# A change to a kernel

A Trainium2 kernel in Tile for eight cores. Each change is traced through the code before it is run; then its result is given, and at the end why.

## The inputs

From the reference program:

~~~python
D_MODEL = 1024
BATCH = 1
SEQ = 256
DEPTH = 2
N_META = 16
BLOCK_Q = 128
HEAD_DIM = 128
FOX_HEADS = 4
SB_HEADS = 4
FOX_WIDTH = FOX_HEADS * HEAD_DIM
SB_WIDTH = SB_HEADS * HEAD_DIM
LRU_WIDTH = 512
LRU_BLOCKS = 8
LRU_BLOCK_DIM = LRU_WIDTH // LRU_BLOCKS
LRU_C = 8.0
CONV_WIDTH = 4
N_BRANCH = 3
D_FF = 2816
N_EXPERTS = 8
TOP_K = 2
D_FF_EXPERT = 3584
N_DENSE = (DEPTH + 1) // 2
N_MOE = DEPTH // 2
RMS_EPS = 1e-6
NEG = -1e30
SPLIT_SIZES = (3 * FOX_WIDTH, FOX_HEADS, 3 * SB_WIDTH, LRU_WIDTH, LRU_WIDTH, N_BRANCH * D_MODEL)
IN_COLS = 3 * FOX_WIDTH + FOX_HEADS + 3 * SB_WIDTH + 2 * LRU_WIDTH + N_BRANCH * D_MODEL
kernel_name = 'hybrid_fox_stickbreak_rglru_moe'
_drawn_inputs = setup_float32
def setup_float32(seed: int = 0) -> dict:
    key = jax.random.key(0)
    ks = iter(jax.random.split(key, 40))
    f32 = jnp.float32
    def nrm(shape, scale):
        return jax.random.normal(next(ks), shape, f32) * scale
    u = jax.random.uniform(next(ks), (DEPTH, LRU_WIDTH), f32, 0.9, 0.999)
    a_base = u ** (1.0 / LRU_C)
    lru_lambda = jnp.log(a_base) - jnp.log1p(-a_base)
    return {
        'x': nrm((BATCH, SEQ, D_MODEL), 1.0),
        'meta_tokens': nrm((N_META, D_MODEL), 1.0),
        'g_mix': 1.0 + nrm((DEPTH, D_MODEL), 0.02),
        'w_in': nrm((DEPTH, D_MODEL, IN_COLS), D_MODEL ** -0.5),
        'b_forget': 3.0 + nrm((DEPTH, FOX_HEADS), 0.5),
        'b_gate': nrm((DEPTH, N_BRANCH * D_MODEL), 0.02),
        'conv_w': nrm((DEPTH, CONV_WIDTH, LRU_WIDTH), CONV_WIDTH ** -0.5),
        'conv_b': nrm((DEPTH, LRU_WIDTH), 0.02),
        'lru_wa': nrm((DEPTH, LRU_BLOCKS, LRU_BLOCK_DIM, LRU_BLOCK_DIM), LRU_BLOCK_DIM ** -0.5),
        'lru_ba': nrm((DEPTH, LRU_WIDTH), 0.02),
        'lru_wx': nrm((DEPTH, LRU_BLOCKS, LRU_BLOCK_DIM, LRU_BLOCK_DIM), LRU_BLOCK_DIM ** -0.5),
        'lru_bx': nrm((DEPTH, LRU_WIDTH), 0.02),
        'lru_lambda': lru_lambda,
        'w_fox_o': nrm((DEPTH, FOX_WIDTH, D_MODEL), FOX_WIDTH ** -0.5),
        'w_sb_o': nrm((DEPTH, SB_WIDTH, D_MODEL), SB_WIDTH ** -0.5),
        'w_lru_o': nrm((DEPTH, LRU_WIDTH, D_MODEL), LRU_WIDTH ** -0.5),
        'w_out': nrm((DEPTH, D_MODEL, D_MODEL), D_MODEL ** -0.5),
        'g_ffn': 1.0 + nrm((DEPTH, D_MODEL), 0.02),
        'ffn_w_gate': nrm((N_DENSE, D_MODEL, D_FF), D_MODEL ** -0.5),
        'ffn_w_up': nrm((N_DENSE, D_MODEL, D_FF), D_MODEL ** -0.5),
        'ffn_w_down': nrm((N_DENSE, D_FF, D_MODEL), D_FF ** -0.5),
        'router_w': nrm((N_MOE, D_MODEL, N_EXPERTS), D_MODEL ** -0.5),
        'moe_w_gate': nrm((N_MOE, N_EXPERTS, D_MODEL, D_FF_EXPERT), D_MODEL ** -0.5),
        'moe_w_up': nrm((N_MOE, N_EXPERTS, D_MODEL, D_FF_EXPERT), D_MODEL ** -0.5),
        'moe_w_down': nrm((N_MOE, N_EXPERTS, D_FF_EXPERT, D_MODEL), D_FF_EXPERT ** -0.5),
        'g_final': 1.0 + nrm((D_MODEL,), 0.02),
    }
def setup_float32(seed=0):
    import zlib
    import numpy as np
    out = dict(_drawn_inputs(seed))
    spreads = {}
    factors = {'b_gate': 2.87, 'lru_ba': 12.923, 'lru_bx': 7.556, 'g_final': 7.935}
    for name, (base, spread) in spreads.items():
        noise = np.random.default_rng([zlib.crc32(name.encode()), seed]).standard_normal(out[name].shape)
        drawn = base * np.exp(spread * noise) if base else spread * noise
        out[name] = __import__('jax').numpy.asarray(drawn.astype(out[name].dtype))
    for name, factor in factors.items():
        out[name] = (out[name] * factor).astype(out[name].dtype)
    return out
def setup_inputs():
    return {k: jnp.asarray(v).astype(jnp.bfloat16) for k, v in setup_float32(0).items()}
~~~

## The kernel

This version passes the check below. Parts that the changes do not touch are left out, as marked.

~~~python
import numpy as np
import concourse.bass as bass
from concourse import mybir
from contextlib import ExitStack
BF = mybir.dt.bfloat16
HF = mybir.dt.float16
F32 = mybir.dt.float32
U32 = mybir.dt.uint32
I32 = mybir.dt.int32
A = mybir.AluOpType
AF = mybir.ActivationFunctionType
AX = mybir.AxisListType
ALL = ("core_a", "core_b", "hbm")
L = 272
NEG = -1e30
EPS = 1e-6
CAP = 96
SCALE = 128 ** -0.5
GELU_C = 0.7978845608028654
LNEXP_SET = 6
SILU_SET = 18
CH = ((0, 128), (1, 128), (2, 16))
def input_shard_spec():
    return {
        "x": (None, None, ALL),
# ... lines 26 to 46 left out
def kernel(tc, ins, outs):
    nc = tc.nc
    V, S, T, P, D = nc.vector, nc.scalar, nc.tensor, nc.gpsimd, nc.sync
    mm = T.matmul
    E = mybir.EngineType
    pid = nc.partition_id()
# ... lines 53 to 65 left out
    bk_t = nc.inline_tensor((same / 1024).astype(np.float32), name="bk_tab")
    def load_table(i):
        S.add_instruction(mybir.InstLoadActFuncSet(
            name=nc.get_next_instruction_name(), engine=E.Activation, ins=[], outs=[], act_func_set_id=i))
    es = ExitStack()
    with es:
        es.enter_context(nc.allow_non_contiguous_dma(reason="small parameter loads"))
        wp = es.enter_context(tc.tile_pool(name="wp", bufs=1))
        cp = es.enter_context(tc.tile_pool(name="cp", bufs=1))
        bp = es.enter_context(tc.tile_pool(name="bp", bufs=1))
        ps = es.enter_context(tc.tile_pool(name="ps", bufs=1, space=bass.MemoryType.PSUM))
        es.enter_context(tc.manual_schedule(engines={E.PE, E.Activation, E.DVE, E.Pool, E.SP}))
        def psa(shape=(128, 512), dt=F32):
            return ps.tile(list(shape), dt, name="psa", tag="a", bufs=4)
        def psb(shape=(128, 512), dt=F32):
            return ps.tile(list(shape), dt, name="psb", tag="b", bufs=2)
        def psc(shape=(128, 512), dt=F32):
            return ps.tile(list(shape), dt, name="psc", tag="c", bufs=2)
        def warm(us):
            t = psb()
            for _ in range(round(us / 0.213)):
                mm(t[:, 0:256], onesb[:], onesb[:].unsqueeze(1).to_broadcast([128, 2, 128]), start=True, stop=True)
        def wslot(tag):
            return wp.tile([128, 12288], BF, name="w" + tag, tag=tag)
        stream = []
        def push(cost, fn):
            stream.append((cost, fn))
        def release(us, after=None):
            first = True
            while stream and us > 0:
                cost, fn = stream.pop(0)
                us -= cost
                d = fn()
                if first and after is not None:
                    tc.add_manual_dep(
                        d.ins, after.ins.name,
                        mybir.DependencyInfo(mybir.DependencyClass.Sync, mybir.DependencyReason.DATA),
                        reason="weight stream pacing")
                first = False
        HG = bp.tile([128, 8, L], HF, name="HG")
        RW = bp.tile([8, 384], HF, name="RW")
        OB = bp.tile([128, 8, L], HF, name="OB")
        LB = bp.tile([64, 8, L], HF, name="LB")
        MB = bp.tile([128, 8, L], HF, name="MB")
        HT = HG[:, :, 0:256].rearrange("p r (t f) -> p r t f", t=2)
        ST = bp.tile([128, 8, 18], F32, name="STB")
        slotD = wp.tile([128, 12288], BF, name="wD", tag="D")
        ACTB = slotD[:, 0:3 * 8 * L].bitcast(HF).rearrange("p (j r t) -> p j r t", j=3, r=8)
        xt = cp.tile([128, 3, 128], BF, name="xt")
        x = ins["x"]
        D.dma_start(out=xt[16:128, 0, :], in_=x[0, 0:112, :])
        S.dma_start(out=xt[0:16, 0, :], in_=ins["meta_tokens"][:, :])
        D.dma_start(out=xt[:, 1, :], in_=x[0, 112:240, :])
        S.dma_start(out=xt[0:16, 2, :], in_=x[0, 240:256, :])
        pc = cp.tile([128, 8], F32, name="pc")
        gm = cp.tile([128, 2], BF, name="gm")
        gf = cp.tile([128, 2], BF, name="gf")
        S.dma_start(out=gm[:], in_=ins["g_mix"].rearrange("l p -> p l"))
        cwb = cp.tile([64, 2, 4], BF, name="cwb")
        pb = cp.tile([128, 3, 2], BF, name="pb")
        wab = cp.tile([64, 2, 2, 64], BF, name="wab")
        bgb = cp.tile([128, 2, 3], BF, name="bgb")
        bfb = cp.tile([1, 2], BF, name="bfb")
        isF, isS, pidc, rowc, negS, mF, mS = (pc[:, i:i + 1] for i in range(7))
        def load_mix(l, tag):
            w = wslot(tag)
            wi = ins["w_in"]
            def part(cost, off, n, dst, c0=0):
                push(cost, lambda: D.dma_start(
                    out=dst[:, :, c0:c0 + n],
                    in_=wi[l, :, bass.ds(off, n)].rearrange("(k p) c -> p k c", p=128)))
# ... lines 137 to 146 left out
            r["f"] = w[:, 10240:10248].rearrange("p (k c) -> p k c", k=8)
            part(0.45, pid % 4 + 1536, 1, r["f"])
            part(0.73, pid * 64 + 3076, 64, r["l"])
            part(0.73, pid * 64 + 3588, 64, r["l"], 64)
            part(1.46, hbase, 128, r["q"])
            part(1.46, hbase + 512, 128, r["k"])
            part(1.46, hbase + 1024, 128, r["v"])
            for b in range(3):
                part(1.46, pid * 128 + (4100 + 1024 * b), 128, r["g"][b])
            push(0.73, lambda: D.dma_start(out=r["lo"], in_=ins["w_lru_o"][l].rearrange("(k p) c -> p k c", p=64)))
            push(0.73, lambda: D.dma_start(out=r["fo"], in_=ins["w_fox_o"][l].rearrange("(k p) c -> p k c", p=128)))
            push(0.73, lambda: D.dma_start(out=r["so"], in_=ins["w_sb_o"][l].rearrange("(k p) c -> p k c", p=128)))
            push(1.46, lambda: D.dma_start(out=r["wo"], in_=ins["w_out"][l].rearrange("(k p) c -> p k c", p=128)))
            return r
        def load_moe(j, tag):
            w = wslot(tag)
            r = (
# ... lines 164 to 167 left out
            for i, n in ((0, "moe_w_gate"), (1, "moe_w_up")):
                for h in range(2):
                    push(1.58, lambda i=i, n=n, h=h: D.dma_start(
                        out=r[i][:, 4 * h:4 * h + 4, :],
                        in_=ins[n][0, 0, 512 * h:512 * h + 512, 512 * j:512 * j + 512].rearrange("(k p) c -> p k c", p=128)))
            for h in range(2):
                push(1.58, lambda h=h: D.dma_start(
                    out=r[2][:, 2 * h:2 * h + 2, :],
                    in_=ins["moe_w_down"][0, 0, 512 * j + 256 * h:512 * j + 256 * h + 256, :].rearrange("(a p) c -> p a c", p=128)))
            return r
        W = {0: load_mix(0, "A")}
# ... lines 179 to 181 left out
        fd = wB[:, 5632:8704].rearrange("p (r j c) -> p r j c", r=8, j=3)
        push(2.2, lambda: D.dma_start(out=fg, in_=ins["ffn_w_gate"][0].rearrange("(k p) c -> p k c", p=128)))
        push(2.2, lambda: D.dma_start(out=fu, in_=ins["ffn_w_up"][0].rearrange("(k p) c -> p k c", p=128)))
        fdsrc = ins["ffn_w_down"][0].rearrange("(r q) c -> r q c", r=8)
        for j, n in CH[0:2] + ((2, 96),):
            push(1.3, lambda j=j, n=n: D.dma_start(
                out=fd[0:n, :, j, :], in_=fdsrc[:, 128 * j:128 * j + n, :].rearrange("r p c -> p r c")))
        W[1] = load_mix(1, "C")
        G = [load_moe(0, "g0"), load_moe(1, "g1")]
        release(1.9)
        for i, n in enumerate(("lru_wa", "lru_wx")):
            D.dma_start(out=wab[:, :, i, :], in_=ins[n].rearrange("l o i j -> i (l o) j"))
        D.dma_start(out=pb[0:64, 2, :], in_=ins["lru_lambda"].rearrange("l c -> c l"))
        S.dma_start(out=pc[:], in_=percore_t[bass.ds(pid, 1), :, :].rearrange("o p c -> p (o c)"))
        S.dma_start(out=bfb[:], in_=ins["b_forget"][:, bass.ds(pid % 4, 1)].rearrange("l o -> o l"))
        S.dma_start(out=cwb[:], in_=ins["conv_w"].rearrange("l j c -> c l j"))
        def small_loads():
            for a, n, i in ((0, "conv_b", 0), (64, "conv_b", 0), (0, "lru_ba", 1), (64, "lru_bx", 1)):
                D.dma_start(out=pb[a:a + 64, i, :], in_=ins[n].rearrange("l c -> c l"))
        def late_loads():
            for l in range(2):
                D.dma_start(out=bgb[:, l, :], in_=ins["b_gate"][l].rearrange("(b c p) -> p b c", b=3, p=128)[:, :, bass.ds(pid, 1)].rearrange("p b c -> p (b c)"))
            D.dma_start(out=gf[:], in_=ins["g_ffn"][:, bass.ds(pid * 128, 128)].rearrange("l p -> p l"))
        onesb = cp.tile([128, 128], BF, name="onesb")
        P.memset(onesb[:], 1.0)
        identb = cp.tile([128, 128], BF, name="identb")
        P.affine_select(out=identb[:], in_=onesb[:], pattern=[[-1, 128]], compare_op=A.is_equal, fill=0.0, base=0, channel_multiplier=1)
        onesf = cp.tile([128, 128], F32, name="onesf")
        P.memset(onesf[:], 1.0)
        onecol = onesf[:, 0:1]
        epsc = cp.tile([128, 1], F32, name="epsc")
        P.memset(epsc[:], EPS)
        rnb = cp.tile([8, 128], BF, name="rnb")
        P.memset(rnb[:], 1.0)
        P.memset(RW[:], 0.0)
        zerob = cp.tile([128, 128], BF, name="zerob")
        P.memset(zerob[:], 0.0)
        gmf = cp.tile([128, 2], F32, name="gmf")
        V.tensor_copy(out=gmf[:], in_=gm[:])
        hT = bp.tile([128, L], F32, name="hT")
        hps = psa([128, L], BF)
        T.transpose(hps[:, 0:128], xt[:, 0, :], identb[:])
        T.transpose(hps[:, 128:256], xt[:, 1, :], identb[:])
        T.transpose(hps[:, 256:272], xt[0:16, 2, :], identb[0:16, 0:16])
        V.tensor_copy(out=hT[:], in_=hps[:])
        NS = 24
        cc = es.enter_context(tc.collective(
            replica_groups=[list(range(8))],
            shared_outs=[HG[:], RW[:], OB[:], LB[:], MB[:], ST[:], slotD[:]], sems=NS))
        semi = [0]
        def bcast(out, in_, **kw):
            s = cc.sems[semi[0]]
            semi[0] += 1
            inc = cc.remote_dma_broadcast_einops(out, in_, remote_sem=s, **kw)
            cc.wait_inc(s, inc, acquire=[out])
        mpctx = tc.tile_pool(name="mp", bufs=1)
        mp = mpctx.__enter__()
        def rsqrt(out, in_, scale=1.0):
            S.activation(out=out, in_=in_, func=AF.Ln, bias=epsc[0:out.shape[0]], scale=scale)
            return S.activation(out=out, in_=out, func=AF.Exp, scale=-0.5)
        def sigmoid_tail(t):
            S.activation(out=t, in_=t, func=AF.Ln, bias=onecol[0:t.shape[0]])
            S.activation(out=t, in_=t, func=AF.Exp, scale=-1.0)
        def norm_send(g):
            hg = mp.tile([128, L], HF, name="hg")
            ih = V.tensor_scalar(out=hg[:], in0=hT[:], scalar1=g, scalar2=None, op0=A.mult)
            sq = mp.tile([128, L], BF, name="sq")
            S.activation(out=sq[:], in_=hT[:], func=AF.Square)
            bcast(HG[:], hg[:], repeat="R p f -> S p R f")
            rp = psc([1, L])
            mm(rp[:], onesb[:, 0:1], sq[:], start=True, stop=True)
            row = mp.tile([1, L], HF, name="row")
            i = V.tensor_scalar(out=row[:], in0=rp[:], scalar1=1.0 / 1024, scalar2=None, op0=A.mult)
            bcast(RW[:, 0:L], row[:], repeat="R p f -> S (R p) f")
            warm(2.6)
            return ih, i
        def proj(wt, kk=8, src=HG):
            t = psa([wt.shape[2], L])
            for k in range(kk):
                mm(t[:], wt[:, k, :], src[:, k, :], start=(k == 0), stop=(k == kk - 1))
            return t
        def rbc_start():
            rp = psc([128, L])
            mm(rp[:], rnb[:], RW[:, 0:L], start=True, stop=True)
            rbc = mp.tile([128, L], F32, name="rbc")
            rsqrt(rbc[:], rp[:])
            return rbc
        def consts2():
            c = {}
            c["identf"] = cp.tile([128, 128], F32, name="identf")
            c["maskT"] = cp.tile([128, 128], BF, name="maskT")
            P.affine_select(out=c["maskT"][:], in_=zerob[:], pattern=[[1, 128]], compare_op=A.is_ge, fill=NEG, base=0, channel_multiplier=-1)
            V.scalar_tensor_tensor(out=c["maskT"][:], in0=identb[:], scalar=negS, in1=c["maskT"][:], op0=A.mult, op1=A.add)
            c["id2"] = cp.tile([64, 2, 64], BF, name="id2")
            for i in range(2):
                P.tensor_copy(out=c["id2"][:, i, :], in_=identb[0:64, 0:64])
            cw = cp.tile([64, 2, 4], F32, name="cw")
            V.tensor_copy(out=cw[:], in_=cwb[:])
            c["cw"] = cw
            c["dg"] = cp.tile([64, 2, 4, 128], BF, name="dg")
            for j in range(4):
                V.tensor_scalar(out=c["dg"][:, 0, j, :], in0=c["id2"][:].rearrange("p a b -> p (a b)"), scalar1=cw[:, 0, j:j + 1], scalar2=None, op0=A.mult)
            c["maskS"] = cp.tile([128, 128], BF, name="maskS")
            P.affine_select(out=c["maskS"][:], in_=zerob[:], pattern=[[-1, 128]], compare_op=A.is_ge, fill=NEG, base=0, channel_multiplier=1)
            triS = cp.tile([128, 128], BF, name="triS")
            P.affine_select(out=triS[:], in_=onesb[:], pattern=[[-1, 128]], compare_op=A.is_ge, fill=0.0, base=0, channel_multiplier=1)
            c["triS"] = cp.tile([128, 128], BF, name="triSm")
            P.tensor_scalar(out=c["triS"][:], in0=triS[:], scalar1=mS, scalar2=None, op0=A.mult)
            c["oneS"] = cp.tile([128, 128], BF, name="oneSm")
            P.tensor_scalar(out=c["oneS"][:], in0=onesb[:], scalar1=mS, scalar2=None, op0=A.mult)
            pf = cp.tile([128, 3, 2], F32, name="pf")
            V.tensor_copy(out=pf[:, 0:2, :], in_=pb[:, 0:2, :])
            V.tensor_copy(out=pf[0:64, 2, :], in_=pb[0:64, 2, :])
            c["cb"] = pf[:, 0, :]
            nba = cp.tile([128, 2], F32, name="nba")
            V.tensor_scalar(out=nba[:], in0=pf[:, 1, :], scalar1=-1.0, scalar2=None, op0=A.mult)
            c["nba"] = nba
            bfn = cp.tile([1, 2], F32, name="bfn")
            V.tensor_scalar(out=bfn[:], in0=bfb[:], scalar1=-1.0, scalar2=None, op0=A.mult)
            c["bfn"] = bfn
            c1 = cp.tile([64, 2, 2], F32, name="c1")
            y0 = cp.tile([64, 2], F32, name="y0")
            y1 = cp.tile([64, 2], F32, name="y1")
            V.tensor_scalar(out=y0[:], in0=pf[0:64, 2, :], scalar1=-1.0, scalar2=None, op0=A.mult)
            V.tensor_scalar(out=y1[:], in0=y0[:], scalar1=40.0, scalar2=None, op0=A.min)
            S.activation(out=y1[:], in_=y1[:], func=AF.Exp)
            S.activation(out=y1[:], in_=y1[:], func=AF.Ln, bias=onecol[0:64])
            V.tensor_tensor(out=y1[:], in0=y1[:], in1=y0[:], op=A.max)
            V.tensor_scalar(out=c1[:, 0, :], in0=y1[:], scalar1=-8.0, scalar2=None, op0=A.mult)
            V.tensor_scalar(out=c1[:, 1, :], in0=y1[:], scalar1=-16.0, scalar2=None, op0=A.mult)
            c["c1"] = c1
            return c
        def consts3(c):
            bg = cp.tile([128, 2, 3], F32, name="bg")
            V.tensor_scalar(out=bg[:], in0=bgb[:], scalar1=-1.0, scalar2=None, op0=A.mult)
            c["bg"] = bg
            gff = cp.tile([128, 2], F32, name="gff")
            V.tensor_copy(out=gff[:], in_=gf[:])
            c["gff"] = gff
            for j in range(4):
                P.tensor_scalar(out=c["dg"][:, 1, j, :], in0=c["id2"][:].rearrange("p a b -> p (a b)"), scalar1=c["cw"][:, 1, j:j + 1], scalar2=None, op0=A.mult)
        C = {}
        blk = ((0, 0, 272, 0), (1, 128, 144, 272), (2, 256, 16, 416))
        K = (128, 128, 16)
        def mixer(l, rel):
            w = W[l]
# ... lines 328 to 331 left out
                load_table(LNEXP_SET)
            rel("norm", i0)
            if l == 0:
                late_loads()
                C.update(consts2())
            rbc = rbc_start()
            cpz = psc([128, 4])
            for j in range(3):
                mm(cpz[:, j:j + 1], RW[:, 128 * j:128 * j + 128], rnb[:, 0:1], start=True, stop=True)
            rcol = mp.tile([128, 3], F32, name="rcol")
            rsqrt(rcol[:], cpz[:, 0:3])
            fps = psc([1, L])
            for k in range(8):
                mm(fps[:], w["f"][:, k, :], HG[:, k, :], start=(k == 0), stop=(k == 7))
            lp = proj(w["l"])
            fy = mp.tile([1, L], F32, name="fy")
            V.scalar_tensor_tensor(out=fy[:], in0=fps[:], scalar=-1.0, in1=rbc[0:1, :], op0=A.mult, op1=A.mult)
            fm = mp.tile([1, L], F32, name="fm")
            V.tensor_scalar(out=fm[:], in0=fy[:], scalar1=C["bfn"][:, l:l + 1], scalar2=40.0, op0=A.add, op1=A.min)
            S.activation(out=fm[:], in_=fm[:], func=AF.Exp)
            S.activation(out=fm[:], in_=fm[:], func=AF.Ln, bias=onecol[0:1])
            xg = mp.tile([128, 3 + L], HF, name="xgl")
            P.memset(xg[0:64, 0:3], 0.0)
            V.tensor_tensor(out=xg[:, 3:3 + L], in0=lp[:], in1=rbc[:], op=A.mult)
            gx = xg[64:128, 3:3 + L]
            qp = proj(w["q"])
            V.scalar_tensor_tensor(out=fy[:], in0=fy[:], scalar=C["bfn"][:, l:l + 1], in1=fm[:], op0=A.add, op1=A.max)
            qT = mp.tile([128, L], HF, name="qT")
            V.scalar_tensor_tensor(out=qT[:], in0=qp[:], scalar=SCALE, in1=rbc[:], op0=A.mult, op1=A.mult)
            kp = proj(w["k"])
            V.tensor_tensor_scan(out=fm[:], data0=onesf[0:1, 0:1].to_broadcast([1, L]), data1=fy[:], initial=0.0, op0=A.mult, op1=A.add)
            kT = mp.tile([128, 384], HF, name="kT")
            P.memset(kT[:, L:384], 0.0)
            V.tensor_tensor(out=kT[:, 0:L], in0=kp[:], in1=rbc[:], op=A.mult)
            chi = mp.tile([1, L], BF, name="chi")
            clo = mp.tile([1, L], BF, name="clo")
            V.tensor_scalar(out=chi[:], in0=fm[:], scalar1=isF[0:1], scalar2=None, op0=A.mult)
            V.scalar_tensor_tensor(out=clo[:], in0=fm[:], scalar=isF[0:1], in1=chi[:], op0=A.mult, op1=A.subtract)
            up = psa([128, L])
            for j in range(4):
                mm(up[:], C["dg"][:, l, j, :], xg[0:64, j:j + L], start=(j == 0), stop=(j == 3))
            u = mp.tile([128, L], HF, name="u")
            S.activation(out=u[:], in_=up[:], func=AF.Identity, bias=C["cb"][:, l:l + 1])
            g2t = mp.tile([128, L], F32, name="g2")
            g2 = g2t[64:128, :]
            P.tensor_tensor(out=g2, in0=gx, in1=gx, op=A.mult)
            P.tensor_scalar(out=g2, in0=g2, scalar1=0.044715, scalar2=1.0, op0=A.mult, op1=A.add)
            P.tensor_tensor(out=g2, in0=g2, in1=gx, op=A.mult)
            zt = psc([128, 432])
            for j, q0, n, c in blk:
                mm(zt[:, c:c + n], kT[:, 128 * j:128 * j + 128], qT[:, q0:L], start=(j == 0), stop=False, skip_group_check=True)
                nd = min(n, 128)
                mm(zt[:, c:c + nd], identb[:], C["maskT"][:, 0:nd], start=False, stop=(j == 2), skip_group_check=True)
            zc = mp.tile([128, 432], F32, name="zc")
            V.tensor_scalar(out=zc[:], in0=zt[:], scalar1=40.0, scalar2=None, op0=A.min)
            ri = psa([128, L])
            mm(ri[:], wab[:, l, :, :].rearrange("p a b -> p (a b)"), u[0:64, :], start=True, stop=True)
            sg = mp.tile([128, L], F32, name="sg")
            S.activation(out=sg[:], in_=ri[:], func=AF.Exp, scale=-1.0, bias=C["nba"][:, l:l + 1])
            S.activation(out=zc[:], in_=zc[:], func=AF.Exp)
            S.activation(out=sg[:], in_=sg[:], func=AF.Ln, bias=onecol)
            S.activation(out=zc[:], in_=zc[:], func=AF.Ln, bias=onecol)
            S.activation(out=sg[:], in_=sg[:], func=AF.Exp, scale=-1.0)
            s0 = psb([128, 384])
            s1 = psb([16, L])
            sblk = ((s0, 0, 0, 128, 128), (s0, 128, 128, 128, 256), (s1, 0, 256, 16, 272))
            for (t, c, q0, nq, nk) in sblk:
                o = t[0:nq, c:c + nk]
                mm(o, qT[:, q0:q0 + nq], kT[:, 0:nk], start=True, stop=False)
                mm(t[0:nq, c + q0:c + q0 + nq], identb[0:nq, 0:nq], C["maskS"][0:nq, 0:nq], start=False, stop=False)
                mm(o, onesb[0:1, 0:nq], chi[:, 0:nk], start=False, stop=False)
                mm(o, onesb[0:1, 0:nq], clo[:, 0:nk], start=False, stop=True)
            mx = mp.tile([128, 3], BF, name="mx")
            V.tensor_reduce(out=mx[:, 0:1], in_=s0[:, 0:128], axis=AX.X, op=A.max)
            V.tensor_reduce(out=mx[:, 1:2], in_=s0[:, 128:384], axis=AX.X, op=A.max)
            V.tensor_reduce(out=mx[0:16, 2:3], in_=s1[:], axis=AX.X, op=A.max)
            vp = psa([128, 3, 128])
            def vproj(j, n):
                for k in range(8):
                    mm(vp[0:n, j, :], HG[:, k, 128 * j:128 * j + n], w["v"][:, k, :], start=(k == 0 and j < 2), stop=(k == 7), skip_group_check=True)
            vproj(0, 128)
            mT = mp.tile([128, 432], HF, name="mT")
            V.tensor_tensor(out=mT[:], in0=zc[:], in1=zt[:], op=A.max)
            for j, q0, n, c in blk:
                for cx in (chi, clo):
                    mm(zt[0:K[j], c:c + n], cx[:, 128 * j:128 * j + K[j]], onesb[0:1, 0:1].to_broadcast([1, n]), start=False, stop=False, skip_group_check=True)
            mrp = psb([1, L])
            for j, n in CH:
                mm(mrp[:, 128 * j:128 * j + n], mx[0:n, j:j + 1], identb[0:n, 0:n], start=True, stop=True)
            mrow = mp.tile([1, L], BF, name="mrow")
            V.tensor_scalar(out=mrow[:], in0=mrp[:], scalar1=mF[0:1], scalar2=None, op0=A.mult)
            vproj(1, 128)
            for j, q0, n, c in blk:
                for i in range(j, 3):
                    a0 = (0, 128, 256)[i]
                    lt = (C["triS"] if i == j else C["oneS"])[0:K[i], :]
                    mm(zt[:, c + a0 - q0:c + n], lt, mT[0:K[i], blk[i][3]:blk[i][3] + L - a0], start=False, stop=False, skip_group_check=True)
            for j, q0, n, c in blk:
                mm(zt[:, c:c + n], onesb[0:1, :], mrow[:, q0:L], start=False, stop=True, skip_group_check=True)
            av = mp.tile([64, L], F32, name="av")
            th = mp.tile([64, L], F32, name="th")
            S.activation(out=th[:], in_=sg[0:64, :], func=AF.Exp, scale=C["c1"][:, 1, l:l + 1])
            S.activation(out=g2, in_=g2, func=AF.Exp, scale=-2 * GELU_C)
            V.tensor_scalar(out=th[:], in0=th[:], scalar1=1.0, scalar2=None, op0=A.min)
            pT = mp.tile([128, 432], HF, name="pT")
            S.activation(out=pT[:], in_=zt[:], func=AF.Exp)
            mm(vp[:, 2, :], zerob[:], HG[:, 0, 0:128], start=True, stop=True)
            vproj(2, 16)
            vt = mp.tile([128, 3, 128], HF, name="vt")
            V.tensor_tensor(out=vt[:], in0=vp[:], in1=rcol[:].unsqueeze(2).to_broadcast([128, 3, 128]), op=A.mult)
            S.activation(out=th[:], in_=th[:], func=AF.Ln, scale=-1.0, bias=onecol[0:64])
            S.activation(out=av[:], in_=sg[0:64, :], func=AF.Exp, scale=C["c1"][:, 0, l:l + 1])
            S.activation(out=th[:], in_=th[:], func=AF.Exp, scale=0.5)
            g3 = mp.tile([64, L], F32, name="g3")
            S.activation(out=g2, in_=g2, func=AF.Ln, bias=onecol[64:128])
            S.activation(out=g2, in_=g2, func=AF.Exp, scale=-1.0)
            P.tensor_tensor(out=g3[:], in0=g2, in1=gx, op=A.mult)
            tg = mp.tile([64, L], F32, name="tg")
            V.tensor_tensor(out=tg[:], in0=sg[64:128, :], in1=u[64:128, :], op=A.mult)
            dp = psa([128, L])
            op = psa([128, L])
            for j, q0, n, c in blk:
                mm(dp[:, q0:L], onesb[0:K[j], :], pT[0:K[j], c:c + n], start=(j == 0), stop=(j == 2))
            for j, q0, n, c in blk:
                mm(op[:, q0:L], vt[0:K[j], j, :], pT[0:K[j], c:c + n], start=(j == 0), stop=(j == 2))
            den = zc[:, 0:L]
            S.activation(out=den, in_=dp[:], func=AF.Ln, scale=isF, bias=isS)
            S.activation(out=den, in_=den, func=AF.Exp, scale=-1.0)
            V.tensor_tensor(out=tg[:], in0=tg[:], in1=th[:], op=A.mult)
            oT = mp.tile([128, L], HF, name="oT")
            i2 = V.tensor_tensor(out=oT[:], in0=op[:], in1=den, op=A.mult)
            bcast(OB[:], oT[:], repeat="R p f -> S p R f")
            rel("o", i2)
            V.tensor_tensor_scan(out=th[:], data0=av[:], data1=tg[:], initial=0.0, op0=A.mult, op1=A.add)
            lo = mp.tile([64, L], HF, name="lo")
            i3 = V.tensor_tensor(out=lo[:], in0=th[:], in1=g3[:], op=A.mult)
            bcast(LB[:], lo[:], repeat="R p f -> S p R f")
            rel("l", i3)
            gp = [None] * 3
            gt = mp.tile([128, 3, L], F32, name="gt")
            for b in range(3):
                gp[b] = proj(w["g"][b])
            if l == 0:
                consts3(C)
            for b in range(3):
                V.tensor_tensor(out=gt[:, b, :], in0=gp[b][:], in1=rbc[:], op=A.mult)
                S.activation(out=gt[:, b, :], in_=gt[:, b, :], func=AF.Exp, scale=-1.0, bias=C["bg"][:, l, b:b + 1])
            sigmoid_tail(gt[:].rearrange("p a b -> p (a b)"))
            yf = proj(w["fo"], 4, OB)
            m0 = mp.tile([128, L], HF, name="m0")
            m1 = mp.tile([128, L], HF, name="m1")
            V.tensor_tensor(out=m0[:], in0=gt[:, 0, :], in1=yf[:], op=A.mult)
            ysb = proj(w["so"], 4, OB[:, 4:8, :])
            V.tensor_tensor(out=m1[:], in0=gt[:, 1, :], in1=ysb[:], op=A.mult)
            V.tensor_tensor(out=m0[:], in0=m0[:], in1=m1[:], op=A.add)
            yl = proj(w["lo"], 8, LB)
            m2 = mp.tile([128, L], HF, name="m2")
            V.tensor_tensor(out=m2[:], in0=gt[:, 2, :], in1=yl[:], op=A.mult)
            mg = mp.tile([128, L], HF, name="mg")
            i4 = V.tensor_tensor(out=mg[:], in0=m2[:], in1=m0[:], op=A.add)
            bcast(MB[:], mg[:], repeat="R p f -> S p R f")
            rel("m", i4)
            warm(2.2)
            dp2 = proj(w["wo"], 8, MB)
            V.tensor_tensor(out=hT[:], in0=dp2[:], in1=hT[:], op=A.add)
        plan0 = {"hg": 1.4, "norm": 18.6, "o": 0, "l": 5.0, "m": 3.0}
        mixer(0, lambda k, i: release(plan0[k], i))
        ih, i0 = norm_send(C["gff"][:, 0:1])
        release(6.2, i0)
        rbc = None
        act = mp.tile([128, 3, L], HF, name="act")
        gt = mp.tile([128, 3, L], F32, name="gt")
        for j, n in ((0, 128), (1, 128), (2, 96)):
            gp = psa([128, L])
            for k in range(8):
                mm(gp[0:n, :], fg[:, k, 128 * j:128 * j + n], HG[:, k, :], start=(k == 0), stop=(k == 7))
            if j == 0:
                rbc = rbc_start()
                load_table(SILU_SET)
            up = psa([128, L])
            for k in range(8):
                mm(up[0:n, :], fu[:, k, 128 * j:128 * j + n], HG[:, k, :], start=(k == 0), stop=(k == 7))
            us = mp.tile([128, L], HF, name="m0")
            V.tensor_tensor(out=gt[0:n, j, :], in0=gp[0:n, :], in1=rbc[0:n, :], op=A.mult)
            ts = mp.tile([128, L], HF, name="m1")
            S.activation(out=ts[0:n, :], in_=gt[0:n, j, :], func=AF.Silu)
            V.tensor_tensor(out=us[0:n, :], in0=up[0:n, :], in1=rbc[0:n, :], op=A.mult)
            i1 = V.tensor_tensor(out=act[0:n, j, :], in0=us[0:n, :], in1=ts[0:n, :], op=A.mult)
            bcast(ACTB[0:n, j, :, :], act[0:n, j, :], repeat="R p f -> S p R f")
        load_table(LNEXP_SET)
        release(2.5, i1)
        fp = psa([128, L])
        first = True
        for j, n in ((0, 128), (1, 128), (2, 96)):
            for r in range(8):
                mm(fp[:], fd[0:n, r, j, :], ACTB[0:n, j, r, :], start=first, stop=(j == 2 and r == 7))
                first = False
        V.tensor_tensor(out=hT[:], in0=fp[:], in1=hT[:], op=A.add)
        G += [load_moe(2, "A"), load_moe(3, "B"), load_moe(4, "D")]
        g8 = cp.tile([128, 8], BF, name="g8")
        D.dma_start(out=g8[:], in_=ins["g_ffn"][1:2, :].rearrange("o (k p) -> p (o k)", p=128))
        rwb = cp.tile([128, 8], BF, name="rwb")
        D.dma_start(out=rwb[:], in_=ins["router_w"][0, :, :])
        gF = cp.tile([128, 256], BF, name="gF")
        for t in range(2):
            for q in range(4):
                D.dma_start(out=gF[64 * t + 16 * q:64 * t + 16 * q + 16, :], in_=ins["g_final"][256 * q:256 * q + 256].partition_broadcast(16))
        Bk = cp.tile([128, 128], F32, name="Bk")
        D.dma_start(out=Bk[:], in_=bk_t[:, :])
# ... lines 541 to 544 left out
        ep = es.enter_context(tc.tile_pool(name="ep", bufs=1, reuse_waits="tile"))
        iota = cp.tile([128, 128], F32, name="iota")
        P.iota(iota[:], pattern=[[1, 128]], base=0, channel_multiplier=0, allow_small_or_imprecise_dtypes=True)
        triX = cp.tile([128, 128], BF, name="triX")
        P.affine_select(out=triX[:], in_=onesb[:], pattern=[[1, 128]], compare_op=A.is_gt, fill=0.0, base=0, channel_multiplier=-1)
        identh = cp.tile([128, 128], HF, name="identh")
        P.tensor_copy(out=identh[:], in_=identb[:])
        hx = hT[:, 16:L]
        gc = C["gff"][:, 1:2]
        hb = ep.tile([128, 256], HF, name="hb")
        V.tensor_copy(out=hb[:], in_=hx)
        sqf = ep.tile([128, 256], HF, name="sqf")
        S.activation(out=sqf[:], in_=hx, func=AF.Square, scale=0.125)
        hhi = ep.tile([128, 256], HF, name="hhi")
        V.tensor_scalar(out=hhi[:], in0=hx, scalar1=gc, scalar2=None, op0=A.mult)
        hlo = ep.tile([128, 256], HF, name="hlo")
        V.scalar_tensor_tensor(out=hlo[:], in0=hx, scalar=gc, in1=hhi[:], op0=A.mult, op1=A.subtract)
# ... lines 562 to 570 left out
        sts = ep.tile([128, 18], F32, name="sts")
        V.tensor_copy(out=sts[:], in_=stp[:].rearrange("p a b -> p (a b)"))
        bcast(ST[:], sts[:], repeat="R p f -> S p R f")
        htok = ep.tile([128, 2, 128], HF, name="htok")
# ... lines 575 to 578 left out
        Er = ep.tile([128, 1024], HF, name="Er")
        io2 = ep.tile([128, 1024], F32, name="io2")
        P.iota(io2[:], pattern=[[1, 1024]], base=0, channel_multiplier=0, allow_small_or_imprecise_dtypes=True)
        P.tensor_scalar(out=Er[:], in0=io2[:], scalar1=rowc, scalar2=None, op0=A.is_equal)
        sm = ep.tile([128, 2, 9], F32, name="sm")
        V.tensor_reduce(out=sm[:].rearrange("p a b -> p (a b)"), in_=ST[:].rearrange("p r f -> p f r"), axis=AX.X, op=A.add)
        rt = ep.tile([128, 2], F32, name="rt")
        rsqrt(rt[:], sm[:, :, 8], 64.0 / 1024)
        m8 = ep.tile([128, 2, 8], F32, name="m8")
        i8 = ep.tile([128, 2, 8], U32, name="i8")
# ... lines 589 to 592 left out
        ixf = ep.tile([128, 2, 2], F32, name="ixf")
        V.tensor_copy(out=ixf[:], in_=i8[:, :, 0:2])
        se = ep.tile([128, 2, 2], F32, name="se")
        V.tensor_scalar(out=se[:], in0=ixf[:], scalar1=pidc, scalar2=None, op0=A.is_equal)
        selb = ep.tile([128, 2], BF, name="selb")
        V.tensor_tensor(out=selb[:], in0=se[:, :, 0], in1=se[:, :, 1], op=A.add)
# ... lines 599 to 602 left out
        rs = ep.tile([128, 2], F32, name="rs")
        V.tensor_tensor(out=rs[:], in0=rt[:], in1=selb[:], op=A.mult)
        pos = ep.tile([128, 2], F32, name="pos")
        V.tensor_copy(out=pos[:], in_=pp[:, 0:2])
        Sg = ep.tile([128, 2, CAP], HF, name="Sg")
        for t in range(2):
            V.tensor_scalar(out=Sg[:, t, :], in0=iota[:, 0:CAP], scalar1=pos[:, t:t + 1], scalar2=rs[:, t:t + 1], op0=A.is_equal, op1=A.mult)
        xg = ep.tile([128, 8, CAP], HF, name="xg")
# ... lines 611 to 616 left out
        dd = ep.tile([128, 2], F32, name="dd")
        V.tensor_tensor(out=dd[:], in0=m8[:, :, 1], in1=m8[:, :, 0], op=A.subtract)
        V.tensor_tensor(out=dd[:], in0=dd[:], in1=rt[:], op=A.mult)
        S.activation(out=dd[:], in_=dd[:], func=AF.Exp)
        load_table(SILU_SET)
        p1 = ep.tile([128, 2], F32, name="p1")
        V.tensor_scalar(out=p1[:], in0=dd[:], scalar1=1.0, scalar2=None, op0=A.add)
        V.reciprocal(out=p1[:], in_=p1[:])
        wt = ep.tile([128, 2], F32, name="wt")
        V.tensor_tensor(out=wt[:], in0=dd[:], in1=se[:, :, 1], op=A.mult)
        V.tensor_tensor(out=wt[:], in0=wt[:], in1=se[:, :, 0], op=A.add)
        V.tensor_tensor(out=wt[:], in0=wt[:], in1=p1[:], op=A.mult)
        Sw = ep.tile([128, 2, CAP], HF, name="Sw")
        for t in range(2):
            V.tensor_scalar(out=Sw[:, t, :], in0=iota[:, 0:CAP], scalar1=pos[:, t:t + 1], scalar2=wt[:, t:t + 1], op0=A.is_equal, op1=A.mult)
        SwT = ep.tile([CAP, 2, 128], HF, name="SwT")
        yps = [psb([CAP, 512]), psb([CAP, 512])]
        acs = {}
        def down(j):
            ac = acs.pop(j)
            wd = G[j][2]
            for a in range(4):
                for h in range(2):
                    mm(yps[h][:], ac[:, a, :], wd[:, a, 512 * h:512 * h + 512], start=(j == 0 and a == 0), stop=(j == 6 and a == 3))
        for j in range(7):
# ... lines 642 to 647 left out
            sl = ep.tile([128, 4, CAP], F32, name="sl", bufs=2)
# ... lines 649 to 652 left out
            ac = ep.tile([128, 4, CAP], HF, name="ac", bufs=2)
# ... lines 654 to 672 left out
        y = ep.tile([CAP, 1024], HF, name="y")
        V.tensor_copy(out=y[:, 0:512], in_=yps[0][:])
        S.copy(out=y[:, 512:1024], in_=yps[1][:])
        part = ep.tile([128, 2, 1024], HF, name="part")
# ... lines 677 to 686 left out
        ss = ep.tile([128, 1], F32, name="ss")
        junk = ep.tile([128, 256], BF, name="junk")
        S.activation(out=junk[:], in_=hp[:], func=AF.Square, accum_out=ss[:])
        nps = psc([128, 4])
        mm(nps[:, 0:1], Bk[:], ss[:], start=True, stop=True)
        rf = ep.tile([128, 1], F32, name="rf")
        rsqrt(rf[:], nps[:, 0:1])
        fin = ep.tile([128, 256], BF, name="fin")
        V.scalar_tensor_tensor(out=fin[:], in0=hp[:], scalar=rf[:], in1=gF[:], op0=A.mult, op1=A.mult)
        F = MB[:, :, 0:256].bitcast(BF)
# ... lines 697 to 704 left out
~~~

## The check

Each version is built for the chip and then run in the instruction-level simulator with its race detector on. The run must end, and the outputs must be finite and agree with the reference within bounds. A version can fail by a data race, a semaphore race, a deadlock, NaN or inf, wrong values, a read of memory that it has not written, or a refusal by the build. The simulator fills memory that was never written with NaN and refuses most reads of bytes that still belong to an earlier tile. Tile gives a tile its slot at its first write; tiles of one tag take their slots in the order in which the code first writes them, while other ready work may be reordered; a deadlock over slots is found when the kernel is built. The race detector takes semaphore waits and drains, with what follows from them, as order. Queue order serves between TensorE's matmuls and transposes, except in the row-tile case below; on another engine it does not order a compute instruction's write after an earlier compute instruction's read, whatever the distance. It also counts as data races, when nothing orders them, two engines on one PSUM bank and 32-partition quadrant, reads included; two matmuls from different row tiles of one tiling mode into one bank and quadrant; and two Pool instructions in which different Q7 cores both read or both write the same 16 partitions, the cores being counted from each operand's start partition. A wait on an engine's compute instruction covers its earlier compute instructions. Most reads of SBUF or PSUM bytes last written under another tensor's name are refused, padding included.

## Change 1, to the kernel above

~~~diff
--- before.py
+++ after.py
@@ -198,10 +198,11 @@
         def small_loads():
             for a, n, i in ((0, "conv_b", 0), (64, "conv_b", 0), (0, "lru_ba", 1), (64, "lru_bx", 1)):
                 D.dma_start(out=pb[a:a + 64, i, :], in_=ins[n].rearrange("l c -> c l"))
+            late_loads()
         def late_loads():
             for l in range(2):
-                D.dma_start(out=bgb[:, l, :], in_=ins["b_gate"][l].rearrange("(b c p) -> p b c", b=3, p=128)[:, :, bass.ds(pid, 1)].rearrange("p b c -> p (b c)"))
-            D.dma_start(out=gf[:], in_=ins["g_ffn"][:, bass.ds(pid * 128, 128)].rearrange("l p -> p l"))
+                S.dma_start(out=bgb[:, l, :], in_=ins["b_gate"][l].rearrange("(b c p) -> p b c", b=3, p=128)[:, :, bass.ds(pid, 1)].rearrange("p b c -> p (b c)"))
+            S.dma_start(out=gf[:], in_=ins["g_ffn"][:, bass.ds(pid * 128, 128)].rearrange("l p -> p l"))
         onesb = cp.tile([128, 128], BF, name="onesb")
         P.memset(onesb[:], 1.0)
         identb = cp.tile([128, 128], BF, name="identb")
@@ -321,6 +322,9 @@
             for j in range(4):
                 P.tensor_scalar(out=c["dg"][:, 1, j, :], in0=c["id2"][:].rearrange("p a b -> p (a b)"), scalar1=c["cw"][:, 1, j:j + 1], scalar2=None, op0=A.mult)
         C = {}
+        chi, clo, mrow = (cp.tile([128, L], BF, name=n) for n in ("chi", "clo", "mrow"))
+        for t in (chi, clo, mrow):
+            V.memset(t[:], 0.0)
         blk = ((0, 0, 272, 0), (1, 128, 144, 272), (2, 256, 16, 416))
         K = (128, 128, 16)
         def mixer(l, rel):
@@ -332,8 +336,12 @@
                 load_table(LNEXP_SET)
             rel("norm", i0)
             if l == 0:
-                late_loads()
                 C.update(consts2())
+            gp = [None] * 3
+            gt = mp.tile([128, 3, L], F32, name="gt")
+            def gate_in(b):
+                V.tensor_tensor(out=gt[:, b, :], in0=gp[b][:], in1=rbc[:], op=A.mult)
+                S.activation(out=gt[:, b, :], in_=gt[:, b, :], func=AF.Exp, scale=-1.0, bias=C["bg"][:, l, b:b + 1])
             rbc = rbc_start()
             cpz = psc([128, 4])
             for j in range(3):
@@ -363,10 +371,8 @@
             kT = mp.tile([128, 384], HF, name="kT")
             P.memset(kT[:, L:384], 0.0)
             V.tensor_tensor(out=kT[:, 0:L], in0=kp[:], in1=rbc[:], op=A.mult)
-            chi = mp.tile([1, L], BF, name="chi")
-            clo = mp.tile([1, L], BF, name="clo")
-            V.tensor_scalar(out=chi[:], in0=fm[:], scalar1=isF[0:1], scalar2=None, op0=A.mult)
-            V.scalar_tensor_tensor(out=clo[:], in0=fm[:], scalar=isF[0:1], in1=chi[:], op0=A.mult, op1=A.subtract)
+            V.tensor_scalar(out=chi[0:1, :], in0=fm[:], scalar1=isF[0:1], scalar2=None, op0=A.mult)
+            V.scalar_tensor_tensor(out=clo[0:1, :], in0=fm[:], scalar=isF[0:1], in1=chi[0:1, :], op0=A.mult, op1=A.subtract)
             up = psa([128, L])
             for j in range(4):
                 mm(up[:], C["dg"][:, l, j, :], xg[0:64, j:j + L], start=(j == 0), stop=(j == 3))
@@ -385,6 +391,16 @@
             zc = mp.tile([128, 432], F32, name="zc")
             V.tensor_scalar(out=zc[:], in0=zt[:], scalar1=40.0, scalar2=None, op0=A.min)
             ri = psa([128, L])
+            s0 = psb([128, 384])
+            s1 = psb([16, L])
+            sblk = ((s0, 0, 0, 128, 128), (s0, 128, 128, 128, 256), (s1, 0, 256, 16, 272))
+            for (t, c, q0, nq, nk) in sblk:
+                mm(t[0:nq, c:c + nk], qT[:, q0:q0 + nq], kT[:, 0:nk], start=(c == 0), stop=False, skip_group_check=True)
+                mm(t[0:nq, c + q0:c + q0 + nq], identb[0:nq, 0:nq], C["maskS"][0:nq, 0:nq], start=False, stop=False, skip_group_check=True)
+            vp = psa([128, 3, 128])
+            def vproj(j, n):
+                for k in range(8):
+                    mm(vp[0:n, j, :], HG[:, k, 128 * j:128 * j + n], w["v"][:, k, :], start=(k == 0 and j < 2), stop=(k == 7), skip_group_check=True)
             mm(ri[:], wab[:, l, :, :].rearrange("p a b -> p (a b)"), u[0:64, :], start=True, stop=True)
             sg = mp.tile([128, L], F32, name="sg")
             S.activation(out=sg[:], in_=ri[:], func=AF.Exp, scale=-1.0, bias=C["nba"][:, l:l + 1])
@@ -392,42 +408,34 @@
             S.activation(out=sg[:], in_=sg[:], func=AF.Ln, bias=onecol)
             S.activation(out=zc[:], in_=zc[:], func=AF.Ln, bias=onecol)
             S.activation(out=sg[:], in_=sg[:], func=AF.Exp, scale=-1.0)
-            s0 = psb([128, 384])
-            s1 = psb([16, L])
-            sblk = ((s0, 0, 0, 128, 128), (s0, 128, 128, 128, 256), (s1, 0, 256, 16, 272))
-            for (t, c, q0, nq, nk) in sblk:
-                o = t[0:nq, c:c + nk]
-                mm(o, qT[:, q0:q0 + nq], kT[:, 0:nk], start=True, stop=False)
-                mm(t[0:nq, c + q0:c + q0 + nq], identb[0:nq, 0:nq], C["maskS"][0:nq, 0:nq], start=False, stop=False)
-                mm(o, onesb[0:1, 0:nq], chi[:, 0:nk], start=False, stop=False)
-                mm(o, onesb[0:1, 0:nq], clo[:, 0:nk], start=False, stop=True)
+            vproj(0, 128)
+            vproj(1, 128)
+            for cx in (chi, clo):
+                for (t, c, q0, nq, nk) in sblk:
+                    mm(t[0:nq, c:c + nk], onesb[:, 0:nq], cx[:, 0:nk], start=False, stop=(cx is clo), skip_group_check=True)
+            mm(vp[:, 2, :], zerob[:], HG[:, 0, 0:128], start=True, stop=True)
+            vproj(2, 16)
+            gp[0] = proj(w["g"][0])
             mx = mp.tile([128, 3], BF, name="mx")
             V.tensor_reduce(out=mx[:, 0:1], in_=s0[:, 0:128], axis=AX.X, op=A.max)
             V.tensor_reduce(out=mx[:, 1:2], in_=s0[:, 128:384], axis=AX.X, op=A.max)
             V.tensor_reduce(out=mx[0:16, 2:3], in_=s1[:], axis=AX.X, op=A.max)
-            vp = psa([128, 3, 128])
-            def vproj(j, n):
-                for k in range(8):
-                    mm(vp[0:n, j, :], HG[:, k, 128 * j:128 * j + n], w["v"][:, k, :], start=(k == 0 and j < 2), stop=(k == 7), skip_group_check=True)
-            vproj(0, 128)
             mT = mp.tile([128, 432], HF, name="mT")
             V.tensor_tensor(out=mT[:], in0=zc[:], in1=zt[:], op=A.max)
-            for j, q0, n, c in blk:
-                for cx in (chi, clo):
-                    mm(zt[0:K[j], c:c + n], cx[:, 128 * j:128 * j + K[j]], onesb[0:1, 0:1].to_broadcast([1, n]), start=False, stop=False, skip_group_check=True)
             mrp = psb([1, L])
             for j, n in CH:
                 mm(mrp[:, 128 * j:128 * j + n], mx[0:n, j:j + 1], identb[0:n, 0:n], start=True, stop=True)
-            mrow = mp.tile([1, L], BF, name="mrow")
-            V.tensor_scalar(out=mrow[:], in0=mrp[:], scalar1=mF[0:1], scalar2=None, op0=A.mult)
-            vproj(1, 128)
+            V.tensor_scalar(out=mrow[0:1, :], in0=mrp[:], scalar1=mF[0:1], scalar2=None, op0=A.mult)
+            for j, q0, n, c in blk:
+                for cx in (chi, clo):
+                    mm(zt[0:K[j], c:c + n], cx[:, 128 * j:128 * j + K[j]], onesb[:, 0:1].to_broadcast([128, n]), start=False, stop=False, skip_group_check=True)
             for j, q0, n, c in blk:
                 for i in range(j, 3):
                     a0 = (0, 128, 256)[i]
                     lt = (C["triS"] if i == j else C["oneS"])[0:K[i], :]
                     mm(zt[:, c + a0 - q0:c + n], lt, mT[0:K[i], blk[i][3]:blk[i][3] + L - a0], start=False, stop=False, skip_group_check=True)
             for j, q0, n, c in blk:
-                mm(zt[:, c:c + n], onesb[0:1, :], mrow[:, q0:L], start=False, stop=True, skip_group_check=True)
+                mm(zt[:, c:c + n], onesb[:], mrow[:, q0:L], start=False, stop=True, skip_group_check=True)
             av = mp.tile([64, L], F32, name="av")
             th = mp.tile([64, L], F32, name="th")
             S.activation(out=th[:], in_=sg[0:64, :], func=AF.Exp, scale=C["c1"][:, 1, l:l + 1])
@@ -435,28 +443,36 @@
             V.tensor_scalar(out=th[:], in0=th[:], scalar1=1.0, scalar2=None, op0=A.min)
             pT = mp.tile([128, 432], HF, name="pT")
             S.activation(out=pT[:], in_=zt[:], func=AF.Exp)
-            mm(vp[:, 2, :], zerob[:], HG[:, 0, 0:128], start=True, stop=True)
-            vproj(2, 16)
             vt = mp.tile([128, 3, 128], HF, name="vt")
             V.tensor_tensor(out=vt[:], in0=vp[:], in1=rcol[:].unsqueeze(2).to_broadcast([128, 3, 128]), op=A.mult)
+            if l == 0:
+                consts3(C)
+            gate_in(0)
             S.activation(out=th[:], in_=th[:], func=AF.Ln, scale=-1.0, bias=onecol[0:64])
             S.activation(out=av[:], in_=sg[0:64, :], func=AF.Exp, scale=C["c1"][:, 0, l:l + 1])
             S.activation(out=th[:], in_=th[:], func=AF.Exp, scale=0.5)
             g3 = mp.tile([64, L], F32, name="g3")
-            S.activation(out=g2, in_=g2, func=AF.Ln, bias=onecol[64:128])
-            S.activation(out=g2, in_=g2, func=AF.Exp, scale=-1.0)
-            P.tensor_tensor(out=g3[:], in0=g2, in1=gx, op=A.mult)
             tg = mp.tile([64, L], F32, name="tg")
             V.tensor_tensor(out=tg[:], in0=sg[64:128, :], in1=u[64:128, :], op=A.mult)
             dp = psa([128, L])
             op = psa([128, L])
             for j, q0, n, c in blk:
                 mm(dp[:, q0:L], onesb[0:K[j], :], pT[0:K[j], c:c + n], start=(j == 0), stop=(j == 2))
+            gp[1] = psa([128, L])
+            def g1part(k0):
+                for k in range(k0, k0 + 4):
+                    mm(gp[1][:], w["g"][1][:, k, :], HG[:, k, :], start=(k == 0), stop=(k == 7))
+            g1part(0)
             for j, q0, n, c in blk:
                 mm(op[:, q0:L], vt[0:K[j], j, :], pT[0:K[j], c:c + n], start=(j == 0), stop=(j == 2))
+            g1part(4)
+            gp[2] = proj(w["g"][2])
             den = zc[:, 0:L]
             S.activation(out=den, in_=dp[:], func=AF.Ln, scale=isF, bias=isS)
             S.activation(out=den, in_=den, func=AF.Exp, scale=-1.0)
+            S.activation(out=g2, in_=g2, func=AF.Ln, bias=onecol[64:128])
+            S.activation(out=g2, in_=g2, func=AF.Exp, scale=-1.0)
+            P.tensor_tensor(out=g3[:], in0=g2, in1=gx, op=A.mult)
             V.tensor_tensor(out=tg[:], in0=tg[:], in1=th[:], op=A.mult)
             oT = mp.tile([128, L], HF, name="oT")
             i2 = V.tensor_tensor(out=oT[:], in0=op[:], in1=den, op=A.mult)
@@ -467,16 +483,10 @@
             i3 = V.tensor_tensor(out=lo[:], in0=th[:], in1=g3[:], op=A.mult)
             bcast(LB[:], lo[:], repeat="R p f -> S p R f")
             rel("l", i3)
-            gp = [None] * 3
-            gt = mp.tile([128, 3, L], F32, name="gt")
-            for b in range(3):
-                gp[b] = proj(w["g"][b])
-            if l == 0:
-                consts3(C)
-            for b in range(3):
-                V.tensor_tensor(out=gt[:, b, :], in0=gp[b][:], in1=rbc[:], op=A.mult)
-                S.activation(out=gt[:, b, :], in_=gt[:, b, :], func=AF.Exp, scale=-1.0, bias=C["bg"][:, l, b:b + 1])
-            sigmoid_tail(gt[:].rearrange("p a b -> p (a b)"))
+            gate_in(1)
+            gate_in(2)
+            sigmoid_tail(gt[:, 0:2, :].rearrange("p a b -> p (a b)"))
+            sigmoid_tail(gt[:, 2, :])
             yf = proj(w["fo"], 4, OB)
             m0 = mp.tile([128, L], HF, name="m0")
             m1 = mp.tile([128, L], HF, name="m1")
~~~

### Trace

1. Hunks, in order.
 - `small_loads` now ends with `late_loads()`, whose three DMAs move from `D` to `S` (buffers bgb, gf).
 - chi, clo, mrow become `cp` tiles [128, 272], memset to 0 on V.
 - The mixer loses its `late_loads()` call. gp, gt and `gate_in` are declared early.
 - chi and clo are written through `[0:1, :]`.
 - s0/s1 (tag b) matmuls and the vp tile (tag a) come before `ri`'s matmul, with `start=(c == 0)`.
 - vproj 0, 1, 2 and gp[0] come before the mx reductions. chi/clo/mrow matmuls become K=128.
 - gate_in(0) and consts3 follow vt. gp[1] is split around op, then gp[2]. The g2 Ln/Exp and g3 go after den.
 - `sigmoid_tail` is split into gt[:, 0:2] and gt[:, 2].

2. Is `late_loads` defined when `small_loads` runs? The call site is not printed. The two defs stand next to each other, so no call falls between them, and the name is resolved only at call time. Any call site that worked after `def small_loads` is therefore past both defs. The new consumers, bg and gff in `consts3`, come after vt in mixer 0. If `small_loads` runs in the left-out mixer lines or earlier, the DMAs are traced first. The printed text drops the only other call, so this rests on `small_loads` being called before pb is read in `consts2`. The passing code needs that call, since pb[0:64, 0:2] is filled nowhere else.

3. Can ACT issue these DMAs? They are plain bf16 copies with no cast, and `S` already issues `percore_t[bass.ds(pid, 1)...]` and `bass.ds(pid % 4, 1)`. The Trainium skill's DMA page makes ACT an HWDGE issuer for plain copies. The targets are fresh, so these DMAs wait for no earlier use of bgb or gf.

4. Do rows 1..127 of chi/clo/mrow hold NaN? `V.memset(t[:], 0.0)` covers 128 x 272 under the same tile names. Row 0 is then rewritten. `mm(t[0:nq, c:c + nk], onesb[:, 0:nq], cx[:, 0:nk])` contracts 128 rows: row 0 gives chi, the others give 0. For zt, lhsT is cx [128, K[j]] and rhs is onesb [128, n]; columns reach 256+16=272, in bounds. `onesb[:]` against `mrow[:, q0:L]` gives widths 272, 144, 16. All values equal the old K=1 products.

5. Does the second layer's write of chi[0:1] race with the first layer's reads? The PE reads are a cross-engine WAR that Tile tracks. The V read (`in1=chi` in clo) is on the same engine, but PE's clo matmuls waited for clo to complete, and V waits for PE matmuls on chi that come after. The zt matmuls alternate chi and clo per block, so the last chi matmul (j=2) follows clo matmuls in PE order. That chain covers it. The memset before the first row write is followed by many V instructions and tracked as WAW.

6. Do the three tiles share a slot? The generator passes `name=n`, which differs. `consts2` makes several `c["..."] = cp.tile(..., name=...)` tiles without a variable to name them, and these coexist in a bufs=1 pool, so the name separates them.

7. PSUM bits in s0. Trip 1: (s0, c=0): start=True clears the 2 KiB bank, columns 0:128 are written, and the mask adds at 0:128. Trip 2: c=128, start=False: columns 128:384 have clear bits, so they are overwritten; the mask adds at 256:384. Trip 3: s1, start=True, its own bank, mask at 256:272. Starting trip 2 would have cleared trip 1's bits before the later chi/clo adds; `start=(c == 0)` prevents that. chi and clo then add where bits are set.

8. vp bits. vproj(0) k=0 clears and fills 0:128. vproj(1) clears again, but group 0 is finished and data remain. `zerob` with start=True zeroes columns 256:384; vproj(2, 16) starts False and adds on 16 rows. vt reads 128 x 384, all written.

9. Tag a, four slots, first writes in layer 0: hps 0, lp 1, qp 2, kp 3, up 0, ri 1, vp 2, gp0 3, dp 0, gp1 1, op 2, gp2 3, yf 0. Releases: up by u (S), ri by sg Exp, vp by vt, gp0 by gate_in(0)'s V op, dp by den Ln. `gp[2] = proj(...)` on PE waits for gate_in(0), which is emitted earlier on V. V before it waits on th Exp and on `bg`'s DMA, neither needing gp2. op takes vp's slot, and op's matmul needs vt anyway. No cycle appears. gp1 is created after op but written first; slots go by first write, so that is harmless.

10. Tag b: warm, s0, s1, mrp. mrp waits for mx reductions, which need chi/clo matmuls already on PE. mrow follows mT on V, and the zt chi matmuls follow mT by zt's WAR. PE reaches mrp without needing mrow. Order closes.

11. Are g weights in SBUF when gp[0] now reads them? Stream in layer 0: release(1.9) takes f, l, l; "hg" 1.4 takes q; "norm" 18.6 takes k, v, g x3 (7.3), then lo, fo, so, wo (10.95), then the FFN parts. `rel("norm", i0)` precedes the projections. For layer 1, "l" 5.0 reaches v, "m" 3.0 takes all three g, and release(6.2) takes lo..wo. The mixer(1) call is not printed, but mixer(0), these releases and the FFN precede any use of it shown. Loads therefore precede reads.

12. gt: slice 0 is written by gate_in(0), 1 and 2 by gate_in(1), (2), each before its tail. gt[:, 0:2, :] flattens contiguously to 544. bg is set by consts3 before the first gate_in; rbc is bound before any call.

13. g2/g3: Ln and Exp move later on S, before P's g3, and lo reads g3 after. The order of values is unchanged and the set stays LNEXP. dp, gp1, op are three banks, so the open gp1 group is not cleared by op's start.

14. Cross-core: HG reads for gates move earlier, still before this core's MB send, which other cores await before sending HG again. Send order OB, LB, MB and semaphore order are unchanged.

15. Space: cp gains 3 x 544 bytes and mp loses the same; ep's total cannot be formed from the print, growth is small.

16. Riskiest access: s0's columns 128:384 written with start=False, closed by the c=0 start clearing the bank. No fault met; the forecast is that it passes, with residual risk in unseen call sites.

Verdict before the run: it passes the check (chance of passing: 86 in 100).

### Result

The version passed the check.

## Why change 1 passed

A near version read memory that it had not written, or went out of bounds:

~~~text
concourse.bass_interp.WorkerFailure: Worker process crashed during simulation: 1 (exit code 1), 2 (exit code 1), 3 (exit code 1), 4 (exit code 1), 5 (exit code 1), 6 (exit code 1), 7 (exit code 1), 8 (exit code 1)
Worker 1 raised RuntimeError: Attempt to read data for psum tensor psa_361 (id: 12) accessed memory that's potentially conflicting with
- psa_296 (line 79, id: 7)
(The other workers' errors are in this exception's `raised`, and on stderr.)
~~~

From that version to this one:

~~~diff
--- before.py
+++ after.py
@@ -392,10 +392,4 @@
             V.tensor_scalar(out=zc[:], in0=zt[:], scalar1=40.0, scalar2=None, op0=A.min)
             ri = psa([128, L])
-            sg = mp.tile([128, L], F32, name="sg")
-            S.activation(out=sg[:], in_=ri[:], func=AF.Exp, scale=-1.0, bias=C["nba"][:, l:l + 1])
-            S.activation(out=zc[:], in_=zc[:], func=AF.Exp)
-            S.activation(out=sg[:], in_=sg[:], func=AF.Ln, bias=onecol)
-            S.activation(out=zc[:], in_=zc[:], func=AF.Ln, bias=onecol)
-            S.activation(out=sg[:], in_=sg[:], func=AF.Exp, scale=-1.0)
             s0 = psb([128, 384])
             s1 = psb([16, L])
@@ -409,4 +403,10 @@
                     mm(vp[0:n, j, :], HG[:, k, 128 * j:128 * j + n], w["v"][:, k, :], start=(k == 0 and j < 2), stop=(k == 7), skip_group_check=True)
             mm(ri[:], wab[:, l, :, :].rearrange("p a b -> p (a b)"), u[0:64, :], start=True, stop=True)
+            sg = mp.tile([128, L], F32, name="sg")
+            S.activation(out=sg[:], in_=ri[:], func=AF.Exp, scale=-1.0, bias=C["nba"][:, l:l + 1])
+            S.activation(out=zc[:], in_=zc[:], func=AF.Exp)
+            S.activation(out=sg[:], in_=sg[:], func=AF.Ln, bias=onecol)
+            S.activation(out=zc[:], in_=zc[:], func=AF.Ln, bias=onecol)
+            S.activation(out=sg[:], in_=sg[:], func=AF.Exp, scale=-1.0)
             vproj(0, 128)
             vproj(1, 128)
~~~

The easiest place to break was the first write of `ri`. The change keeps `ri = psa([128, L])` where it was, but places the s0/s1 matmuls and `vp`'s allocation between it and `mm(ri[:], wab[:, l, :, :].rearrange("p a b -> p (a b)"), u[0:64, :], start=True, stop=True)`. What keeps it right is that this matmul still comes before `S.activation(out=sg[:], in_=ri[:], func=AF.Exp, ...)`.

The near version has the sg block directly after `ri = psa([128, L])`, ahead of that matmul. The rule, from the check's text, is that a tile gets its slot at its first write and that most reads of bytes still belonging to an earlier tile are refused. In the near version the read comes before the only matmul that writes `ri`, so it has no write to wait on and meets bytes that still belong to the slot's earlier tile. The message refuses a read of `psa_361` because it conflicts with `psa_296`. It gives no variable names, but both tiles come from `psa()`, so both are of tag a, and `ri` is the only PSUM tile that the moved lines read. The ids 7 and 12 fit too: in code order the PSUM tiles run `lp`, `qp`, `kp`, `up`, `zt`, `ri`, and `lp` held the slot that step 9 gives to `ri`. Both hunks only move the sg/zc block behind the matmul, and that version passes. The zc activations moved too, but `zc` is an SBUF tile written just above, so they do not explain a PSUM read.

The other delicate place, `start=(c == 0)` for s0, also holds: block c=128 must not clear the bits of columns 0:128.

On a chip. No chip run of this version is shown, and a pass in the simulator leaves that open.

The trace in hindsight. The recounts agree: the "norm" release covers 7.3 + 3.65 = 10.95 before the FFN parts, `gt[:, 0:2, :]` flattens to 544, and s0's masks fall at 0:128 and 256:384. Steps 7, 8 and 9 carry the PSUM reasoning. The gap is `ri`: step 1 notes work placed ahead of its matmul and step 9 gives it slot 1, "ri by sg Exp", but no step checks that the matmul still precedes that Exp, which is what the near version broke. Step 2 rests on the unseen call of `small_loads`; step 11 on the unseen `rel("hg", ...)` and second mixer call. For the simulator, the pass settles those, the tile naming of step 6 and the space of step 15.

To carry over. When a reordering puts other work between a PSUM tile's allocation and its first matmul, check that every reader of the tile still comes after that matmul in the code, since the tile has no slot until that write.
